# A change to a kernel

A Trainium2 kernel in raw Bass. Each change is traced through the code before it is run; then its result is given, and at the end why.

## The inputs

From the reference program:

~~~python
D_MODEL = 1024
BATCH = 1
SEQ = 1024
DEPTH = 2
N_MIXERS = 4
BLOCK = 128
CONV_K = 4
ROPE_THETA = 10000.0
EPS = 1e-6
LN_EPS = 1e-5
DEEPNORM_ALPHA = (2 * DEPTH) ** 0.25
DEEPNORM_BETA = (8 * DEPTH) ** -0.25
GDN_HEADS = 8
GDN_DK = 128
GDN_DV = 128
GDN_CHUNK = 64
GDN_QK = GDN_HEADS * GDN_DK
GDN_V = GDN_HEADS * GDN_DV
GDN_CONV = 2 * GDN_QK + GDN_V
GDN_IN = GDN_CONV + GDN_V + 2 * GDN_HEADS
SWA_HEADS = 16
SWA_KV_HEADS = 2
SWA_HD = 64
SWA_WINDOW = 128
SWA_Q = SWA_HEADS * SWA_HD
SWA_KV = SWA_KV_HEADS * SWA_HD
SWA_IN = SWA_Q + 2 * SWA_KV + SWA_Q
FOX_HEADS = 16
FOX_HD = 64
FOX_W = FOX_HEADS * FOX_HD
FOX_IN = 4 * FOX_W + FOX_HEADS
MLSTM_HEADS = 8
MLSTM_DQK = 64
MLSTM_DV = 128
MLSTM_CHUNK = 64
MLSTM_QKW = MLSTM_HEADS * MLSTM_DQK
MLSTM_V = MLSTM_HEADS * MLSTM_DV
MLSTM_IN = 2 * MLSTM_QKW + 3 * MLSTM_V + 2 * MLSTM_HEADS
kernel_name = "hybrid_interleaved_gdn_swa_fox_mlstm"
~~~

The reference program's inputs, by name, type and shape:

~~~text
x: float32 [1, 1024, 1024]
a_w_in: float32 [1, 1024, 4112]
a_conv: float32 [1, 4, 3072]
a_a_log: float32 [1, 8]
a_dt_bias: float32 [1, 8]
a_norm_g: float32 [1, 128]
a_w_out: float32 [1, 1024, 1024]
b_w_in: float32 [1, 1024, 2304]
b_sinks: float32 [1, 16]
b_w_out: float32 [1, 1024, 1024]
c_w_in: float32 [0, 1024, 4112]
c_f_bias: float32 [0, 16]
c_q_norm: float32 [0, 64]
c_k_norm: float32 [0, 64]
c_w_out: float32 [0, 1024, 1024]
d_w_in: float32 [0, 1024, 4112]
d_conv: float32 [0, 4, 1024]
d_gate_bias: float32 [0, 16]
d_norm_g: float32 [0, 128]
d_w_out: float32 [0, 1024, 1024]
ln_g: float32 [2, 1024]
ln_b: float32 [2, 1024]
~~~

## The kernel

This version passes the check below. Parts that the changes do not touch are left out, as marked.

~~~python
from contextlib import ExitStack
import numpy as np
import concourse.bass as bass
from concourse import mybir
F32 = mybir.dt.float32
F32R = mybir.dt.float32r
ALU = mybir.AluOpType
ACT = mybir.ActivationFunctionType
P = 128
SEQ = 1024
DM = 1024
NT = SEQ // P
NK = DM // P
HALF = 512
ALPHA = float(4 ** 0.25)
EPS = 1e-6
LN_EPS = 1e-5
NEG = -1e30
GH = 8
CONV_K = 4
QKV_TILES = 3 * GH
TILES = QKV_TILES + GH
GDN_IN = 4112
GATE_COL = 128 * TILES
QKV_GROUPS = 2 * QKV_TILES
SH = 16
HD = 64
KVH = 2
SWA_Z0 = 1280
SCALE = HD ** -0.5
UNITS = SH // 4 * NT
WR = 10
SLICES = 3 * NK
PASSES = 3
GROUP = NK * PASSES
STEP = 6
AT_OUT = (0.11, 0.12, 0.14)
AT_TOKEN, AT_TOKEN_STEP = (0.16, 0.22), 0.014
AT_MATRIX, AT_MATRIX_STEP = 0.28, 0.018
AT_INVERSE, AT_INVERSE_STEP = 0.45, 0.02
AT_SCAN, AT_SCAN_STEP = 0.55, 0.023
LAST_INVERSE, LAST_SCAN, LAST_SCAN_STEP = 0.18, 0.28, 0.028
def plan(p):
    if p < GH:
        groups = list(range(6 * p, 6 * p + 6))
    elif p < GH + 2:
        groups = list(range(QKV_GROUPS + GH * (p - GH), QKV_GROUPS + GH * (p - GH + 1)))
    else:
        groups = []
    last = 2 * TILES - 2
    events = []
    for i, g in enumerate(groups):
        t0 = GROUP * i
        for q in range(0, GROUP, STEP):
            events.append((t0 + q, 0, ("mm", g, q)))
        end = t0 + GROUP - 0.5
        events.append((end, 1, ("end", g, 0)))
        if g % 2 == 0 and g // 2 + 1 < TILES:
            events.append((t0 + 4, 1, ("weights", g // 2 + 1, 0)))
            if g // 2 + 2 < TILES:
                events.append((t0 + 16, 1, ("fetch", g // 2 + 2, 0)))
        if g % 2 == 0 and g // 2 + 1 < TILES:
            events.append((t0 + 9, 1, ("low", g // 2 + 1, 0)))
        for k in range(5 if g < QKV_GROUPS else 2):
            if g < last:
                events.append((end + 0.2 + k * 4.2, 2, ("piece", g, k)))
            elif k == 0:
                events.append((end + 0.2, 2, ("piece", g, k)))
    span = GROUP * max(len(groups), 1)
    slots = []
    if 0 <= p - 3 < GH:
        slots += [(AT_OUT[0], ("OF", 0)), (AT_OUT[1], ("OS", 0)), (AT_OUT[2], ("OT", 0))]
    if 0 <= p - 1 < GH:
        for i in range(2):
            slots += [(AT_TOKEN[i], ("T", i))]
            slots += [(AT_TOKEN[i] + AT_TOKEN_STEP * (q + 0.5), ("TA", 4 * i + q)) for q in range(4)]
        slots += [(AT_MATRIX + AT_MATRIX_STEP * c, ("M", c)) for c in range(NT + 1)]
    for r in (p - 3, p - 2):
        if 0 <= r < GH:
            inverse, scan, step = (AT_INVERSE, AT_SCAN, AT_SCAN_STEP) if r < GH - 1 else \
                                  (LAST_INVERSE, LAST_SCAN, LAST_SCAN_STEP)
            items = [(inverse + AT_INVERSE_STEP * i, ("L", i - 1) if i else ("X", 0)) for i in range(5)]
            items += [(scan + step * (3 * c + i), ("ABC"[i], c)) for c in range(NT) for i in range(3)]
            shift = p - 2 - r
            slots += [(at - shift, (n, c, r)) for at, (n, c) in items if 0 <= at - shift < 1]
    for at, item in slots:
        events.append((at * span, 3, (item + (0,))[:3]))
    events.sort(key=lambda e: (e[0], e[1]))
    out = [e[2] for e in events]
    if p == GH + 2:
        out += [("piece", last, 1), ("piece", last + 1, 1)]
    return out
PLANS = [plan(p) for p in range(GH + 3)]
class Link:
    def __init__(self, eng, sem):
        self.eng, self.sem, self.n = eng, sem, 0
    def next(self, ins):
        ins.then_inc(self.sem, 1)
        self.n += 1
    def wait(self):
        self.eng.wait_ge(self.sem, self.n)
def hybrid_trunk(nc, x, a_w_in, a_conv, a_a_log, a_dt_bias, a_norm_g, a_w_out, b_w_in, b_sinks, b_w_out,
# ... lines 103 to 106 left out
    blocks_in = nc.dram_tensor("blocks_in", [2, NT * 4, 32, 32], F32).ap()
    blocks_out = nc.dram_tensor("blocks_out", [2, NT * 4, 32, 32], F32).ap()
    ctx = ExitStack()
    with ctx:
        def sem(name):
            return ctx.enter_context(nc.semaphore(name))
        def sbuf(stack, name, shape, dt=F32):
            return stack.enter_context(nc.sbuf_tensor(name, shape, dt))
        ps = ctx.enter_context(nc.psum_tensor("ps", [P, 8, HALF], F32))
# ... lines 116 to 122 left out
        vT = sbuf(st, "vT", [P, SEQ])
        k_dec = [sbuf(st, f"k_dec{i}", [P, NT, P]) for i in range(2)]
        v_tok = [sbuf(st, f"v_tok{i}", [P, NT, P]) for i in range(2)]
        aT = [sbuf(st, f"aT{i}", [P, NT, P]) for i in range(2)]
        nT = [sbuf(st, f"nT{i}", [P, NT, P]) for i in range(2)]
# ... lines 128 to 142 left out
        decay = [sbuf(st, f"decay{i}", [P, P]) for i in range(2)]
        blocks = sbuf(st, "blocks", [32, 32, 32])
        rank1 = sbuf(st, "rank1", [32, 256])
        tri = sbuf(st, "tri", [P, P])
        causal = sbuf(st, "causal", [P, P])
        sc = {n: sbuf(st, "sc_" + n, [P, GH, NT]) for n in
              ("beta", "g", "gc", "exp", "nexp", "kdec", "elast", "ssk", "ssq", "cj", "ncj", "rk", "aq", "sso")}
        bias2 = sbuf(st, "bias2", [P, 2, GH])
        convw = sbuf(st, "convw", [P, CONV_K, QKV_TILES])
        norm_g = sbuf(st, "norm_g", [P, 1])
        sq_junk = sbuf(st, "sq_junk", [P, 2, P])
        sso_junk = sbuf(st, "sso_junk", [P, 2, P])
        gates = vT[0:16, :]
        conv_rows = qT[0][0:CONV_K, :]
        gt = conv[:, :].rearrange("p (a h c) -> p a h c", a=8, h=GH)
        st.close()
        st = ExitStack()
# ... lines 160 to 208 left out
        s_wlo = sem("s_wlo")
        s_group = sem("s_group")
        s_gev = sem("s_gev")
        s_gtr = sem("s_gtr")
        s_gd = sem("s_gd")
        s_ga = sem("s_ga")
        s_gc = sem("s_gc")
        s_halo = sem("s_halo")
        s_evac = sem("s_evac")
        s_tap = sem("s_tap")
        s_th = sem("s_th")
        s_silu = sem("s_silu")
        s_zth = sem("s_zth")
        s_zt = sem("s_zt")
        s_gated = sem("s_gated")
        s_dve = sem("s_dve")
        s_act = sem("s_act")
        s_tr = sem("s_tr")
        s_sq = sem("s_sq")
        s_tev = sem("s_tev")
        s_ak = sem("s_ak")
        s_rk = sem("s_rk")
        s_vs = sem("s_vs")
        s_gcr = sem("s_gcr")
        s_dp = sem("s_dp")
        s_dt = sem("s_dt")
        s_kk = sem("s_kk")
        s_m = sem("s_m")
        s_pin = sem("s_pin")
        s_pb = sem("s_pb")
        s_pool = sem("s_pool")
        s_inv = sem("s_inv")
        s_pout = sem("s_pout")
        s_xt = sem("s_xt")
        s_xr = sem("s_xr")
# ... lines 244 to 252 left out
        s_su = sem("s_su")
        s_av = sem("s_av")
        s_state = sem("s_state")
        s_o = sem("s_o")
        s_sso = sem("s_sso")
        s_of = sem("s_of")
        s_fs = sem("s_fs")
        s_oscaled = sem("s_oscaled")
        s_ot = sem("s_ot")
        s_otev = sem("s_otev")
        s_out = sem("s_out")
        L = []
# ... lines 265 to 301 left out
        def bank_free(eng, g):
            if g < 0:
                eng.wait_ge(s_gev, g + 3)
            elif g < QKV_GROUPS:
                eng.wait_ge(s_evac, g + 1)
            else:
                eng.wait_ge(s_zt, g - QKV_GROUPS + 1)
        def channel_tile(w):
            return (w % 3) * GH + w // 3 if w < QKV_TILES else w
        @block.sync
        def _(sp):
# ... lines 313 to 319 left out
            for h in range(GH):
# ... lines 321 to 324 left out
                sp.wait_ge(s_pin, 64 * (h + 1))
                sp.dma_start(blocks[:, :, :], blocks_in[h % 2]).then_inc(s_pb, 16)
                sp.wait_ge(s_inv, h + 1)
                sp.dma_start(blocks_out[h % 2], blocks[:, :, :]).then_inc(s_pout, 16)
                sp.wait_ge(s_pout, 16 * (h + 1))
                if h:
# ... lines 331 to 336 left out
            def out_stage(i):
                s = L[i]
                if i == 0:
                    sp.wait_ge(s_gated, 2 * GH)
                else:
                    sp.wait_ge(s_bg, NK)
# ... lines 343 to 382 left out
        def _(pool):
# ... lines 384 to 399 left out
            for h in range(GH):
                pool.wait_ge(s_pb, 16 * (h + 1))
                for m in range(30, 0, -1):
# ... lines 403 to 408 left out
                    inner.wait()
                flat = blocks[:, :, :].rearrange("p a b -> p (a b)")
                pool.memset(flat[:, 0:1024:33], 1.0).then_inc(s_inv, 1)
            if stop == 0:
# ... lines 413 to 427 left out
        def _(pe):
# ... lines 429 to 446 left out
            def project(g, q):
                w, b = g // 2, g % 2
                if q == 0:
                    pe.wait_ge(s_whi, w + 2)
                    pe.wait_ge(s_wlo, w + 2)
                    if g >= 0:
                        bank_free(pe, g - 2)
                for i in range(q, q + STEP):
                    k, j = i // PASSES, i % PASSES
                    lhs = (w_hi, w_hi, w_lo)[j][w % 2]
                    rhs = (act_hi, act_lo, act_hi)[j]
                    mm = pe.matmul(ps[:, g % 2, :], lhs[:, k, :], rhs[:, k, HALF * b:HALF * (b + 1)],
                                   start=(i == 0), stop=(i == GROUP - 1))
                if q + STEP == GROUP:
                    mm.then_inc(s_group, 1)
            for g in (-2, -1):
                for q in range(0, GROUP, STEP):
                    project(g, q)
            pe.wait_ge(s_gev, 2)
# ... lines 466 to 468 left out
            pe.wait_ge(s_gd, 3)
            g_all = sc["g"][:, :, :].rearrange("p h c -> p (h c)")
            pe.matmul(ps[:, 3, 128:192], tri[:, :], g_all, start=True, stop=True)
            pe.matmul(ps[:, 3, 192:256], tri[:, P - 1:P].broadcast_to([P, P]), g_all,
                      start=True, stop=True).then_inc(s_gc, 1)
            def token_major(h, i):
                if i == 0:
                    pe.wait_ge(s_silu, 6 * (h + 1))
                    if h >= 1:
                        pe.wait_ge(s_m, NT * h)
                    if h >= 2:
                        pe.wait_ge(s_xl, 2 * (h - 1))
                        pe.wait_ge(s_otev, 2 * (h - 1))
                if 2 * h + i > 0:
                    pe.wait_ge(s_tev, 2 * h + i)
                for bank, src in ((6, qT[h % 3]), (7, kT[h % 3]), (5, vT)):
                    for c in range(4):
                        mm = pe.transpose(ps[:, bank, c * P:(c + 1) * P],
                                          src[:, (4 * i + c) * P:(4 * i + c + 1) * P], ident[:, :])
                mm.then_inc(s_tr, 1)
            def scores(h, c):
                if c == 0:
                    pe.wait_ge(s_tev, 2 * h + 2)
                else:
                    pe.wait_ge(s_dp, NT * h + c)
                pe.matmul(ps[:, 7, 0:P], sc["g"][:, h, c:c + 1].broadcast_to([P, P]), tri[:, :],
                          start=True, stop=True).then_inc(s_gcr, 1)
                if c >= 2:
                    pe.wait_ge(s_m, NT * h + c - 1)
                bank = 5 + c % 2
                cut = slice(c * P, (c + 1) * P)
                pe.matmul(ps[:, bank, 0:P], kT[h % 3][:, cut], kT[h % 3][:, cut], start=True, stop=True)
                pe.matmul(ps[:, bank, P:2 * P], kT[h % 3][:, cut], qT[h % 3][:, cut],
                          start=True, stop=True).then_inc(s_kk, 1)
            def level(h, i):
                n = nT[h % 2]
                if i == 0:
                    pe.wait_ge(s_xr, h + 1)
                    pe.wait_ge(s_m, NT * min(h + 2, GH))
                    if h >= 1:
                        pe.wait_ge(s_otev, 2 * h)
# ... lines 510 to 535 left out
            def with_state(h, c):
                if c == 0:
                    return
                cut = slice(c * P, (c + 1) * P)
                pe.wait_ge(s_state, 7 * h + c)
                pe.wait_ge(s_o, NT * h + c)
                pe.matmul(ps[:, 2, 0:P], kT[h % 3][:, cut], state[:, :], start=True, stop=True).then_inc(s_ks, 1)
                if 7 * h + c - 1 > 0:
                    pe.wait_ge(s_oq, 7 * h + c - 1)
                pe.matmul(ps[:, 3, 0:P], qT[h % 3][:, cut], state[:, :], start=True, stop=True).then_inc(s_qs, 1)
            def solve(h, c):
                if c == 0:
                    pe.wait_ge(s_xl, 2 * h + 2)
                    pe.wait_ge(s_vs, h + 1)
                    rhs = v_tok[h % 2][:, 0, :]
                else:
                    pe.wait_ge(s_resid, 7 * h + c)
                    rhs = resid[:, :]
                if 7 * h + c > 0:
                    pe.wait_ge(s_oq, 7 * h + c)
                pe.matmul(ps[:, 3, P:2 * P], xT[:, c, :], rhs, start=True, stop=True).then_inc(s_y, 1)
            def update(h, c):
                pe.wait_ge(s_vnew, NT * h + c + 1)
                if c == 0 and h >= 1:
                    pe.wait_ge(s_o, NT * h)
                if c < NT - 1:
                    pe.matmul(ps[:, 4, 0:P], k_dec[h % 2][:, c, :], v_new[:, :], start=True, stop=True)\
                      .then_inc(s_su, 1)
                pe.matmul(ps[:, 2, P:2 * P], aT[h % 2][:, c, :], v_new[:, :], start=True, stop=True)\
                  .then_inc(s_av, 1)
            def transpose_out(h):
                pe.wait_ge(s_oscaled, h + 1)
                pe.wait_ge(s_m, NT * min(h + 2, GH))
                for b in range(2):
                    for c in range(4):
                        mm = pe.transpose(ps[:, 5 + b, c * P:(c + 1) * P], o_tok[:, 4 * b + c, :], ident[:, :])
                    mm.then_inc(s_ot, 1)
# ... lines 573 to 592 left out
                def turn(t):
                    pe.wait_ge(s["ln"], t + 1)
                    for b in range(2):
                        n = 2 * t + b
                        if n >= 4:
                            pe.wait_ge(s["xlo"], n - 3)
                        for k in range(4):
                            mm = pe.transpose(ps[:, 4 + n % 4, k * P:(k + 1) * P],
                                              tok[:, t, (4 * b + k) * P:(4 * b + k + 1) * P], ident[:, :])
                        mm.then_inc(s["xtr"], 1)
# ... lines 603 to 641 left out
            def turn_tokens(n):
                pe.wait_ge(q_rope, n + 1)
                if n >= 2:
                    pe.wait_ge(q_tev, n - 1)
                for c in range(2 if n < NT else 4):
                    mm = pe.transpose(ps[:, 2 + n % 2, c * P:(c + 1) * P], qr[:, n % 2, c * P:(c + 1) * P], ident[:, :])
                mm.then_inc(q_tr, 1)
# ... lines 649 to 655 left out
            def logits(u):
                jj, n = u // NT, u % NT
                if u >= 1:
                    pe.wait_ge(s_logit, u)
                for i in range(4):
                    r = 64 * (i % 2)
                    mm = pe.matmul(ps[:, 2 + i % 2, 256 * (i // 2):256 * (i // 2 + 1)],
                                   bT[r:r + 64, 2 * jj + i // 2, n * P:(n + 1) * P],
                                   kd[r:r + 64, jj // 2, n * P:(n + 2) * P], start=True, stop=True)
                mm.then_inc(s_s, 1)
# ... lines 666 to 680 left out
            def turn_probs(u):
                pe.wait_ge(s_norm, u + 1)
                for w, done in ((0, s_pe0), (1, s_pe1)):
                    if u >= 1:
                        pe.wait_ge(done, u)
                    for i in range(4):
                        mm = pe.transpose(ps[:, 4 + w, i * P:(i + 1) * P], logit[:, u % 2, i, w * P:(w + 1) * P],
                                          ident[:, :])
                    mm.then_inc(s_pt, 1)
# ... lines 690 to 712 left out
        def _(act):
            own = Link(act, s_act)
            def fetch(w):
                if w >= 0:
                    act.wait_ge(s_wlo, w + 1)
                if w < 0:
                    act.dma_start(w_raw[:, :, 0:16], wa_tiles[:, :, GATE_COL:GDN_IN]).then_inc(s_wraw, 16)
                else:
                    c0 = P * channel_tile(w)
                    act.dma_start(w_raw[:, :, :], wa_tiles[:, :, c0:c0 + P]).then_inc(s_wraw, 16)
            def high(w):
                act.wait_ge(s_wraw, 16 * (w + 2))
                if w >= 1:
                    act.wait_ge(s_group, 2 * w)
                act.activation(w_hi[w % 2][:, :, :], w_raw[:, :, :], ACT.Copy).then_inc(s_whi, 1)
            fetch(-1)
            act.wait_ge(s_const, 5)
            high(-1)
            for n in range(2 * NT):
                act.wait_ge(s_xtr, n + 1)
                t, b = n // 2, n % 2
                act.activation(act_hi[:, 4 * b:4 * b + 4, t * P:(t + 1) * P],
                               ps[:, 4 + n % 4, :].rearrange("p (k q) -> p k q", k=4), ACT.Copy).then_inc(s_xhi, 1)
                if n == 1:
                    fetch(0)
            high(0)
            fetch(1)
            for b in range(2):
                act.wait_ge(s_group, b + 1)
                act.activation(gates[:, HALF * b:HALF * (b + 1)], ps[0:16, b, :], ACT.Copy).then_inc(s_gev, 1)
            act.wait_ge(s_gd, 1)
            act.activation(gt[:, 4], gt[:, 0], ACT.Exp).then_inc(s_ga, 1)
# ... lines 745 to 750 left out
            act.activation(sc["exp"][:, :, :], sc["gc"][:, :, :], ACT.Exp).then_inc(s_ga, 1)
            act.activation(sc["kdec"][:, :, :], gt[:, 1], ACT.Exp).then_inc(s_ga, 1)
            act.activation(sc["elast"][:, :, :], gt[:, 0], ACT.Exp).then_inc(s_ga, 1)
            def evacuate(g):
                b = g % 2
                act.wait_ge(s_group, g + 3)
                if g >= QKV_GROUPS:
                    if g == QKV_GROUPS:
                        act.wait_ge(s_silu, QKV_GROUPS)
                    else:
                        act.wait_ge(s_zt, g - QKV_GROUPS)
                    act.activation(th[:, :], ps[:, b, :], ACT.Tanh, scale=0.5).then_inc(s_zth, 1)
                    return
                if g >= 2:
                    act.wait_ge(s_tap, g - 1)
                    act.wait_ge(s_halo, g // 2)
                if b:
                    act.wait_ge(s_evac, g)
                    act.activation(xs[:, 1, 0:CONV_K - 1], xs[:, 0, HALF:HALF + CONV_K - 1], ACT.Copy)\
                       .then_inc(s_halo, 1)
                act.activation(xs[:, b, CONV_K - 1:], ps[:, b, :], ACT.Copy).then_inc(s_evac, 1)
            def gate_tanh(g):
                act.wait_ge(s_tap, g + 1)
                if g:
                    act.wait_ge(s_silu, g)
                act.activation(th[:, :], conv[:, :], ACT.Tanh).then_inc(s_th, 1)
            def token_major(h, c):
                i, q = c // 4, c % 4
                if q == 0:
                    act.wait_ge(s_tr, 2 * h + i + 1)
                    if h >= 2:
                        act.wait_ge(s_av, NT * (h - 1))
                kc = ps[:, 7, q * P:(q + 1) * P]
                n = 2 * (NT * h + c)
                if n >= 2:
                    act.wait_ge(s_sq, n - 1)
                act.activation(sq_junk[:, 0, :], ps[:, 6, q * P:(q + 1) * P], ACT.Square,
                               accum_out=sc["ssq"][:, h, c:c + 1]).then_inc(s_sq, 1)
                if n >= 2:
                    act.wait_ge(s_sq, n)
                act.activation(sq_junk[:, 1, :], kc, ACT.Square, accum_out=sc["ssk"][:, h, c:c + 1])\
                   .then_inc(s_sq, 1)
                act.activation(k_dec[h % 2][:, c, :], kc, ACT.Copy, scale=sc["kdec"][:, h, c:c + 1])
                if q == 3:
                    act.activation(v_tok[h % 2][:, 4 * i:4 * i + 4, :],
                                   ps[:, 5, :].rearrange("p (c q) -> p c q", c=4), ACT.Copy).then_inc(s_tev, 1)
            def squares(h, c):
                act.wait_ge(s_o, NT * h + c + 1)
                if NT * h + c >= 2:
                    act.wait_ge(s_sso, NT * h + c - 1)
                act.activation(sso_junk[:, c % 2, :], o_tok[:, c, :], ACT.Square, accum_out=sc["sso"][:, h, c:c + 1])\
                   .then_inc(s_sso, 1)
            for p, events in enumerate(PLANS):
                h, o = p - 1, p - 3
                for kind, a, b in events:
                    r = b
                    if kind == "end":
                        evacuate(a)
                    elif kind == "piece" and a < QKV_GROUPS and b == 3:
                        gate_tanh(a)
                    elif kind == "weights":
                        high(a)
                    elif kind == "fetch":
                        fetch(a)
                    elif kind == "TA":
                        token_major(h, a)
                    elif kind == "OF":
                        act.wait_ge(s_of, o + 1)
                        act.activation(sc["sso"][:, o, :], sc["sso"][:, o, :], ACT.Sqrt).then_inc(s_fs, 1)
                    elif kind == "OT":
                        for q in range(2):
                            act.wait_ge(s_ot, 2 * o + q + 1)
                            act.activation(tok[:, o, HALF * q:HALF * (q + 1)], ps[:, 5 + q, :], ACT.Copy)\
                               .then_inc(s_otev, 1)
                    elif kind == "M":
                        if a == 1:
                            act.wait_ge(s_ak, h + 1)
                            act.activation(sc["rk"][:, h, :], sc["rk"][:, h, :], ACT.Sqrt).then_inc(s_rk, 1)
                        if a < NT:
                            act.wait_ge(s_dp, NT * h + a + 1)
                            act.activation(decay[a % 2][:, :], decay[a % 2][:, :], ACT.Exp).then_inc(s_dt, 1)
                    elif kind == "L" and a == 0:
                        act.wait_ge(s_lv, 4 * r + 1)
                        src = ps[:, 6, 0:256].rearrange("p (c j) -> p c j", c=NT)
                        act.activation(uT[32:64, :, 0:32], src[32:64], ACT.Copy)
                        act.activation(uT[96:128, :, 0:32], src[96:128], ACT.Copy).then_inc(s_ut, 1)
                    elif kind == "L" and a == 2:
                        act.wait_ge(s_lv, 4 * r + 3)
                        act.activation(uT[64:128, :, :], ps[64:128, 6, :].rearrange("p (c j) -> p c j", c=NT),
                                       ACT.Copy).then_inc(s_ut, 1)
                    elif kind == "A" and a >= 1:
                        act.wait_ge(s_qs, 7 * r + a)
                        act.activation(q_state[:, :], ps[:, 3, 0:P], ACT.Copy, scale=sc["exp"][:, r, a:a + 1])\
                           .then_inc(s_oq, 1)
                        squares(r, a - 1)
                    elif kind == "B":
                        act.wait_ge(s_y, NT * r + a + 1)
                        act.activation(v_new[:, :], ps[:, 3, P:2 * P], ACT.Copy, scale=sc["cj"][:, r, a:a + 1])\
                           .then_inc(s_vnew, 1)
                    elif kind == "C" and a == NT - 1:
                        squares(r, a)
            def out_stage(i):
# ... lines 853 to 858 left out
                for k in range(NK):
                    if i == 0:
                        act.wait_ge(s_gated, 2 * (k + 1))
                    else:
                        act.wait_ge(s_bg, k + 1)
                    act.activation(act_hi[:, k, :], src[:, k, :], ACT.Copy).then_inc(s["ohi"], 1)
                    if k == 0:
                        act.wait_ge((s_gated, s_bg)[i], (2 * GH, NK)[i])
                    act.wait_ge(s["wr"][k % 2], 16 * (k // 2 + 1))
                    act.activation(wo_hi[:, k, :], wo_raw[:, k % 2, :], ACT.Copy).then_inc(s["wohi"], 1)
                def high_x(t):
                    for b in range(2):
                        n = 2 * t + b
                        act.wait_ge(s["xtr"], n + 1)
                        act.activation(act_hi[:, 4 * b:4 * b + 4, t * P:(t + 1) * P],
                                       ps[:, 4 + n % 4, :].rearrange("p (k q) -> p k q", k=4), ACT.Copy)\
                           .then_inc(s["xhi"], 1)
                for t in range(NT):
                    act.wait_ge(s["st"], t + 1)
                    act.activation(mv[:, t % 2, 3:4], mv[:, t % 2, 2:3], ACT.Sqrt).then_inc(s["sqrt"], 1)
                    if i == 0 and t >= 1:
                        high_x(t - 1)
# ... lines 881 to 886 left out
            def high_slice(n):
                w = 256 if n < NK else HALF
                act.wait_ge(q_raw[n % 2], 16 * (n // 2 + 1))
                if n >= WR:
                    act.wait_ge(q_group, NT * ((n - WR) // NK + 1))
                act.activation(ws_hi[:, n % WR, 0:w], ws_raw[:, n % 2, 0:w], ACT.Copy).then_inc(q_hi, 1)
            for n in range(WR):
                high_slice(n)
# ... lines 895 to 908 left out
            def high_gate(j):
                act.wait_ge(z_rawd, 16 * (j + 1))
                if j >= 2:
                    act.wait_ge(z_group, 2 * (j - 1))
                act.activation(z_hi[j % 2][:, :, :], z_raw[:, :, :], ACT.Copy).then_inc(z_his, 1)
            high_gate(0)
            for u in range(UNITS + 2):
# ... lines 916 to 928 left out
                if u < UNITS and u % 2:
                    g = u // 2
                    act.wait_ge(z_group, g + 1)
                    if g:
                        act.wait_ge(z_t, g)
                    act.activation(zt[:, :], ps[:, g % 2, :], ACT.Tanh, scale=0.5).then_inc(z_th, 1)
                if u % 4 == 1 and u // 4 + 1 < NK:
                    high_gate(u // 4 + 1)
            out_stage(1)
        @block.vector
        def _(dve):
            own = Link(dve, s_dve)
            def low(w):
                dve.wait_ge(s_whi, w + 2)
                dve.tensor_tensor(w_lo[w % 2][:, :, :], w_raw[:, :, :], w_hi[w % 2][:, :, :].bitcast(F32),
                                  ALU.subtract).then_inc(s_wlo, 1)
# ... lines 945 to 958 left out
            own.next(dve.tensor_tensor(gt[:, 1], lg[:, GH:2 * GH, :],
                                       bias2[:, 0, :].unsqueeze(2).broadcast_to([P, GH, NT]), ALU.add))
            dve.tensor_scalar(gt[:, 0], lg[:, 0:GH, :], -1.0, 80.0, ALU.mult, ALU.min).then_inc(s_gd, 1)
            own.wait()
            own.next(dve.tensor_scalar(gt[:, 2], gt[:, 1], -1.0, None, ALU.mult))
            own.wait()
            dve.tensor_tensor(gt[:, 3], gt[:, 1], gt[:, 2], ALU.min).then_inc(s_gd, 1)
            dve.wait_ge(s_ga, 3)
            own.next(dve.scalar_tensor_tensor(gt[:, 2], gt[:, 1], 0.0, gt[:, 6], ALU.max, ALU.add))
            own.next(dve.tensor_scalar(gt[:, 7], gt[:, 4], 1.0, None, ALU.add))
            own.wait()
            dve.scalar_tensor_tensor(sc["g"][:, :, :], gt[:, 2], -1.0,
                                     bias2[:, 1, :].unsqueeze(2).broadcast_to([P, GH, NT]), ALU.mult, ALU.mult)\
               .then_inc(s_gd, 1)
            own.next(dve.reciprocal(sc["beta"][:, :, :], gt[:, 7]))
            dve.wait_ge(s_gc, 1)
            gcp = ps[:, 3, 128:192].rearrange("p (h c) -> p h c", h=GH)
            glp = ps[:, 3, 192:256].rearrange("p (h c) -> p h c", h=GH)
            dve.tensor_copy(sc["gc"][:, :, :], gcp).then_inc(s_gd, 1)
            dve.tensor_copy(gt[:, 0], glp).then_inc(s_gd, 1)
# ... lines 979 to 983 left out
            def piece(g, k):
                w, b = g // 2, g % 2
                if g >= QKV_GROUPS:
                    zacc = xs[:, b, CONV_K - 1:]
                    z = g - QKV_GROUPS
                    if k == 0:
                        dve.wait_ge(s_zth, z + 1)
                        dve.wait_ge(s_tap, QKV_GROUPS)
                        if z >= 2:
                            dve.wait_ge(s_gated, z - 1)
                        dve.scalar_tensor_tensor(zacc, th[:, :], 1.0, ps[:, b, :], ALU.add, ALU.mult).then_inc(s_zt, 1)
                    else:
                        dve.wait_ge(s_zt, z + 1)
# ... lines 997 to 1010 left out
                elif k < CONV_K:
                    own.wait()
                    ins = dve.scalar_tensor_tensor(conv[:, :], xs[:, b, k:k + HALF], convw[:, k, tile:tile + 1], conv[:, :],
                                                   ALU.mult, ALU.add)
                    if k == CONV_K - 1:
                        ins.then_inc(s_tap, 1)
                    else:
                        own.next(ins)
                else:
                    dve.wait_ge(s_th, g + 1)
                    kind = w % 3
                    if kind == 2:
                        if h >= 1:
                            dve.wait_ge(s_tr, 2 * h)
                        dst = vT
                    else:
                        if h >= 3:
                            dve.wait_ge(s_y, NT * (h - 2))
                        dst = (qT, kT)[kind][h % 3]
                    dve.scalar_tensor_tensor(dst[:, HALF * b:HALF * (b + 1)], th[:, :], 1.0, conv[:, :],
                                             ALU.add, ALU.mult).then_inc(s_silu, 1)
            def scalars(h):
                dve.wait_ge(s_tev, 2 * h + 2)
                dve.tensor_scalar(sc["rk"][:, h, :], sc["ssk"][:, h, :], EPS, None, ALU.add).then_inc(s_ak, 1)
                dve.wait_ge(s_ak, h + 1)
                own.next(dve.tensor_scalar(sc["ssk"][:, h, :], sc["ssk"][:, h, :], EPS, None, ALU.add))
                own.wait()
                own.next(dve.reciprocal(sc["ssk"][:, h, :], sc["ssk"][:, h, :]))
                own.next(dve.tensor_scalar(sc["aq"][:, h, :], sc["ssq"][:, h, :], EPS, P * EPS, ALU.add, ALU.mult))
                own.wait()
                own.next(dve.tensor_tensor(sc["cj"][:, h, :], sc["ssk"][:, h, :], sc["beta"][:, h, :], ALU.mult))
                own.wait()
                own.next(dve.tensor_scalar(sc["ncj"][:, h, :], sc["cj"][:, h, :], -1.0, None, ALU.mult))
            def exponents(h, c):
                dve.wait_ge(s_gcr, NT * h + c + 1)
                if NT * h + c >= 2:
                    dve.wait_ge(s_m, NT * h + c - 1)
                dve.scalar_tensor_tensor(decay[c % 2][:, :], ps[:, 7, 0:P], sc["gc"][:, h, c:c + 1], causal[:, :],
                                         ALU.subtract, ALU.min).then_inc(s_dp, 1)
            def matrices(h, c):
                dve.wait_ge(s_dt, NT * h + c + 1)
                dve.wait_ge(s_kk, NT * h + c + 1)
                bank = 5 + c % 2
                if c == 0:
                    own.wait()
                own.next(dve.scalar_tensor_tensor(nT[h % 2][:, c, :], ps[:, bank, 0:P], sc["ncj"][:, h, c:c + 1],
                                                  decay[c % 2][:, :], ALU.mult, ALU.mult))
                dve.tensor_tensor(aT[h % 2][:, c, :], ps[:, bank, P:2 * P], decay[c % 2][:, :], ALU.mult)\
                   .then_inc(s_m, 1)
            for p, events in enumerate(PLANS):
                h, o = p - 1, p - 3
                for kind, a, b in events:
                    r = b
                    if kind == "piece":
                        piece(a, b)
                    elif kind == "low":
                        low(a)
                    elif kind == "OF":
                        dve.wait_ge(s_sso, NT * (o + 1))
                        dve.scalar_tensor_tensor(sc["sso"][:, o, :], sc["sso"][:, o, :], 1.0 / P, sc["aq"][:, o, :],
                                                 ALU.mult, ALU.add).then_inc(s_of, 1)
                    elif kind == "OS":
                        dve.wait_ge(s_fs, o + 1)
                        own.next(dve.reciprocal(sc["aq"][:, o, :], sc["sso"][:, o, :]))
                        own.wait()
                        dve.tensor_tensor(o_tok[:, :, :], o_tok[:, :, :],
                                          sc["aq"][:, o, :].unsqueeze(2).broadcast_to([P, NT, P]), ALU.mult)\
                           .then_inc(s_oscaled, 1)
                    elif kind == "M":
                        if a == 0:
                            scalars(h)
                        if a < NT:
                            exponents(h, a)
                        if a >= 1:
                            matrices(h, a - 1)
                        if a == NT:
                            dve.wait_ge(s_rk, h + 1)
                            dve.tensor_tensor(v_tok[h % 2][:, :, :], v_tok[h % 2][:, :, :],
                                              sc["rk"][:, h, :].unsqueeze(2).broadcast_to([P, NT, P]), ALU.mult)\
                               .then_inc(s_vs, 1)
                    elif kind == "X":
                        dve.wait_ge(s_xt, 64 * (r + 1))
                        if r >= 1:
                            dve.wait_ge(s_ot, 2 * r)
                        dve.memset(xr[0:32, :, 32:64], 0.0)
                        dve.transpose(xr[0:32, :, 0:32], xT[0:32, :, 0:32])
                        dve.transpose(xr[32:64, :, 32:64], xT[32:64, :, 32:64])
                        dve.transpose(xr[64:96, :, 0:32], xT[64:96, :, 64:96]).then_inc(s_xr, 1)
                    elif kind == "L" and a == 1:
                        dve.wait_ge(s_lv, 4 * r + 2)
                        src = ps[:, 7, 0:256].rearrange("p (c j) -> p c j", c=NT)
                        dve.tensor_copy(xT[0:32, :, 32:64], src[0:32])
                        dve.tensor_copy(xT[64:96, :, 96:128], src[64:96])
                        dve.tensor_copy(xr[32:64, :, 0:32], src[32:64]).then_inc(s_xl, 1)
                    elif kind == "L" and a == 3:
# ... lines 1106 to 1108 left out
                    elif kind == "A" and a >= 1:
                        dve.wait_ge(s_ks, 7 * r + a)
                        if a == 1:
                            dve.wait_ge(s_vs, r + 1)
                        dve.scalar_tensor_tensor(resid[:, :], ps[:, 2, 0:P], sc["nexp"][:, r, a:a + 1],
                                                 v_tok[r % 2][:, a, :], ALU.mult, ALU.add).then_inc(s_resid, 1)
                    elif kind == "C":
                        if a < NT - 1:
# ... lines 1117 to 1119 left out
                            else:
                                dve.wait_ge(s_state, 7 * r + a)
                                dve.scalar_tensor_tensor(state[:, :], state[:, :], sc["elast"][:, r, a:a + 1],
                                                         ps[:, 4, 0:P], ALU.mult, ALU.add).then_inc(s_state, 1)
                        dve.wait_ge(s_av, NT * r + a + 1)
                        if a == 0:
                            dve.tensor_copy(o_tok[:, 0, :], ps[:, 2, P:2 * P]).then_inc(s_o, 1)
                        else:
                            dve.wait_ge(s_oq, 7 * r + a)
                            dve.tensor_tensor(o_tok[:, a, :], ps[:, 2, P:2 * P], q_state[:, :], ALU.add)\
                               .then_inc(s_o, 1)
            def out_stage(i):
# ... lines 1132 to 1141 left out
                def low_x(t):
                    for b in range(2):
                        n = 2 * t + b
                        dve.wait_ge(s["xhi"], n + 1)
                        cut = (slice(None), slice(4 * b, 4 * b + 4), slice(t * P, (t + 1) * P))
                        dve.tensor_tensor(act_lo[cut], ps[:, 4 + n % 4, :].rearrange("p (k q) -> p k q", k=4),
                                          act_hi[cut].bitcast(F32), ALU.subtract).then_inc(s["xlo"], 1)
                dve.wait_ge(s["params"], 32)
                for t in range(NT):
# ... lines 1151 to 1159 left out
                    for half in range(2):
                        cut = slice(HALF * half, HALF * (half + 1))
                        dve.scalar_tensor_tensor(yr[:, q, cut], x_old[:, cut], ALPHA, ps[:, 2 * q + half, :],
                                                 ALU.mult, ALU.add).then_inc(s["yev"], 1)
                    for half in range(2):
                        dve.wait_ge(s["yev"], 2 * t + half + 1)
# ... lines 1166 to 1168 left out
                    own.wait()
                    dve.tensor_scalar(mv[:, q, 2:3], mv[:, q, 1:2], LN_EPS, None, ALU.add).then_inc(s["st"], 1)
                    dve.wait_ge(s["sqrt"], t + 1)
                    own.next(dve.reciprocal(mv[:, q, 3:4], mv[:, q, 3:4]))
# ... lines 1173 to 1178 left out
                    dst = tok[:, t, :] if i == 0 else yr[:, q, :]
                    dve.tensor_tensor(dst, yr[:, q, :], lnb[:, :], ALU.add).then_inc(s["ln"], 1)
                    if i == 0 and t >= 1:
                        low_x(t - 1)
# ... lines 1183 to 1188 left out
            def low_slice(n):
                w = 256 if n < NK else HALF
                dve.wait_ge(q_hi, n + 1)
                dve.tensor_tensor(ws_lo[:, n % WR, 0:w], ws_raw[:, n % 2, 0:w], ws_hi[:, n % WR, 0:w].bitcast(F32),
                                  ALU.subtract).then_inc(q_lo, 1)
# ... lines 1194 to 1196 left out
            for n in range(3 * NT):
# ... lines 1198 to 1220 left out
                if bl == 0:
                    dst = qr[:, n % 2, 0:2 * w].rearrange("p (h e d) -> p h e d", h=KVH, e=2)
                    own.next(dve.tensor_tensor(dst[:, :, 0, :], a, b, ALU.add))
                    dve.tensor_tensor(dst[:, :, 1, :], a, b, ALU.add).then_inc(q_rope, 1)
                else:
                    dve.tensor_tensor(qr[:, n % 2, :].rearrange("p (h d) -> p h d", h=heads), a, b, ALU.add)\
                       .then_inc(q_rope, 1)
            def low_gate(j):
                dve.wait_ge(z_his, j + 1)
                dve.tensor_tensor(z_lo[j % 2][:, :, :], z_raw[:, :, :], z_hi[j % 2][:, :, :].bitcast(F32),
                                  ALU.subtract).then_inc(z_los, 1)
            low_gate(0)
            dve.wait_ge(q_c, 6)
            for u in range(UNITS + 2):
# ... lines 1235 to 1290 left out
                if u < UNITS and u % 2:
# ... lines 1292 to 1296 left out
                    dve.scalar_tensor_tensor(zg[:, j % 2, HALF * b:HALF * (b + 1)], zt[:, :], 1.0, ps[:, g % 2, :],
                                             ALU.add, ALU.mult).then_inc(z_t, 1)
                if u % 4 == 1 and u // 4 + 1 < NK:
                    low_gate(u // 4 + 1)
            out_stage(1)
_INS = ["x", "a_w_in", "a_conv", "a_a_log", "a_dt_bias", "a_norm_g", "a_w_out", "b_w_in", "b_sinks", "b_w_out",
        "ln_g", "ln_b"]
def rope_tables():
    half = HD // 2
    inv = np.float32(10000.0) ** (-np.arange(half, dtype=np.float32) / np.float32(half))
    ang = np.arange(SEQ, dtype=np.float32)[:, None] * inv[None, :]
    cos, sin = np.cos(ang), np.sin(ang)
    return (np.concatenate([cos, cos], axis=1).astype(np.float32),
            np.concatenate([-sin, sin], axis=1).astype(np.float32))
def kernel(**inputs):
# ... lines 1312 to 1317 left out
    for name, a in named:
        arrays[f"in_{name}"] = a
        args.append(nc.dram_tensor(f"in_{name}", a.shape, mybir.dt.from_np(a.dtype), kind="ExternalInput").ap())
    args.append(nc.dram_tensor("out_0", (1, SEQ, DM), F32, kind="ExternalOutput").ap())
# ... lines 1322 to 1325 left out
~~~

## The check

Each version is built for the chip and then run in the instruction-level simulator with its race detector on. The run must end, and the outputs must be finite and agree with the reference within bounds. A version can fail by a data race, a semaphore race, a deadlock, NaN or inf, wrong values, a read of memory that it has not written, or a refusal by the build. The simulator fills memory that was never written with NaN and refuses most reads of bytes that still belong to an earlier tile. The race detector takes semaphore waits and drains, with what follows from them, as order. Queue order serves between TensorE's matmuls and transposes, except in the row-tile case below; on another engine it does not order a compute instruction's write after an earlier compute instruction's read, whatever the distance. It also counts as data races, when nothing orders them, two engines on one PSUM bank and 32-partition quadrant, reads included; two matmuls from different row tiles of one tiling mode into one bank and quadrant; and two Pool instructions in which different Q7 cores both read or both write the same 16 partitions, the cores being counted from each operand's start partition. A wait on an engine's compute instruction covers its earlier compute instructions. Most reads of SBUF or PSUM bytes last written under another tensor's name are refused, padding included.

## Change 1, to the kernel above

~~~diff
--- before.py
+++ after.py
@@ -33,13 +33,13 @@
 SLICES = 3 * NK
 PASSES = 3
 GROUP = NK * PASSES
-STEP = 6
-AT_OUT = (0.11, 0.12, 0.14)
-AT_TOKEN, AT_TOKEN_STEP = (0.16, 0.22), 0.014
-AT_MATRIX, AT_MATRIX_STEP = 0.28, 0.018
-AT_INVERSE, AT_INVERSE_STEP = 0.45, 0.02
-AT_SCAN, AT_SCAN_STEP = 0.55, 0.023
-LAST_INVERSE, LAST_SCAN, LAST_SCAN_STEP = 0.18, 0.28, 0.028
+STEP = 3
+AT_ROOTS, AT_SCALE, AT_OUT = 0.175, 0.185, 0.2
+AT_TOKEN = (0.215, 0.25)
+AT_MATRIX, AT_MATRIX_STEP = 0.29, 0.02
+AT_BLOCKS, AT_INVERSE, AT_INVERSE_STEP = 0.4, 0.465, 0.02
+AT_SCAN, AT_SCAN_STEP = 0.54, 0.026
+LAST_BLOCKS, LAST_INVERSE, LAST_SCAN, LAST_SCAN_STEP = 0.21, 0.23, 0.32, 0.028
 def plan(p):
     if p < GH:
         groups = list(range(6 * p, 6 * p + 6))
@@ -68,18 +68,20 @@
                 events.append((end + 0.2, 2, ("piece", g, k)))
     span = GROUP * max(len(groups), 1)
     slots = []
+    if 0 <= p - 3 < GH or 0 <= p - 2 < GH:
+        slots += [(AT_ROOTS, ("OF", 0))]
     if 0 <= p - 3 < GH:
-        slots += [(AT_OUT[0], ("OF", 0)), (AT_OUT[1], ("OS", 0)), (AT_OUT[2], ("OT", 0))]
+        slots += [(AT_SCALE, ("OS", 0)), (AT_OUT, ("OT", 0))]
+    if 0 <= p - 2 < GH:
+        slots += [(AT_SCALE, ("VS", 0))]
     if 0 <= p - 1 < GH:
-        for i in range(2):
-            slots += [(AT_TOKEN[i], ("T", i))]
-            slots += [(AT_TOKEN[i] + AT_TOKEN_STEP * (q + 0.5), ("TA", 4 * i + q)) for q in range(4)]
+        slots += [(AT_TOKEN[i], ("T", i)) for i in range(2)]
         slots += [(AT_MATRIX + AT_MATRIX_STEP * c, ("M", c)) for c in range(NT + 1)]
     for r in (p - 3, p - 2):
         if 0 <= r < GH:
-            inverse, scan, step = (AT_INVERSE, AT_SCAN, AT_SCAN_STEP) if r < GH - 1 else \
-                                  (LAST_INVERSE, LAST_SCAN, LAST_SCAN_STEP)
-            items = [(inverse + AT_INVERSE_STEP * i, ("L", i - 1) if i else ("X", 0)) for i in range(5)]
+            blocks, inverse, scan, step = (AT_BLOCKS, AT_INVERSE, AT_SCAN, AT_SCAN_STEP) if r < GH - 1 else \
+                                          (LAST_BLOCKS, LAST_INVERSE, LAST_SCAN, LAST_SCAN_STEP)
+            items = [(blocks, ("X", 0))] + [(inverse + AT_INVERSE_STEP * i, ("L", i)) for i in range(4)]
             items += [(scan + step * (3 * c + i), ("ABC"[i], c)) for c in range(NT) for i in range(3)]
             shift = p - 2 - r
             slots += [(at - shift, (n, c, r)) for at, (n, c) in items if 0 <= at - shift < 1]
@@ -221,10 +223,12 @@
         s_zth = sem("s_zth")
         s_zt = sem("s_zt")
         s_gated = sem("s_gated")
+        s_kd = sem("s_kd")
         s_dve = sem("s_dve")
         s_act = sem("s_act")
         s_tr = sem("s_tr")
         s_sq = sem("s_sq")
+        s_sk = sem("s_sk")
         s_tev = sem("s_tev")
         s_ak = sem("s_ak")
         s_rk = sem("s_rk")
@@ -481,6 +485,7 @@
                         pe.wait_ge(s_otev, 2 * (h - 1))
                 if 2 * h + i > 0:
                     pe.wait_ge(s_tev, 2 * h + i)
+                    pe.wait_ge(s_sk, 4 * (2 * h + i))
                 for bank, src in ((6, qT[h % 3]), (7, kT[h % 3]), (5, vT)):
                     for c in range(4):
                         mm = pe.transpose(ps[:, bank, c * P:(c + 1) * P],
@@ -489,6 +494,7 @@
             def scores(h, c):
                 if c == 0:
                     pe.wait_ge(s_tev, 2 * h + 2)
+                    pe.wait_ge(s_sk, NT * (h + 1))
                 else:
                     pe.wait_ge(s_dp, NT * h + c)
                 pe.matmul(ps[:, 7, 0:P], sc["g"][:, h, c:c + 1].broadcast_to([P, P]), tri[:, :],
@@ -774,26 +780,25 @@
                 if g:
                     act.wait_ge(s_silu, g)
                 act.activation(th[:, :], conv[:, :], ACT.Tanh).then_inc(s_th, 1)
-            def token_major(h, c):
-                i, q = c // 4, c % 4
-                if q == 0:
-                    act.wait_ge(s_tr, 2 * h + i + 1)
-                    if h >= 2:
-                        act.wait_ge(s_av, NT * (h - 1))
-                kc = ps[:, 7, q * P:(q + 1) * P]
-                n = 2 * (NT * h + c)
-                if n >= 2:
-                    act.wait_ge(s_sq, n - 1)
-                act.activation(sq_junk[:, 0, :], ps[:, 6, q * P:(q + 1) * P], ACT.Square,
-                               accum_out=sc["ssq"][:, h, c:c + 1]).then_inc(s_sq, 1)
-                if n >= 2:
-                    act.wait_ge(s_sq, n)
-                act.activation(sq_junk[:, 1, :], kc, ACT.Square, accum_out=sc["ssk"][:, h, c:c + 1])\
-                   .then_inc(s_sq, 1)
-                act.activation(k_dec[h % 2][:, c, :], kc, ACT.Copy, scale=sc["kdec"][:, h, c:c + 1])
-                if q == 3:
-                    act.activation(v_tok[h % 2][:, 4 * i:4 * i + 4, :],
-                                   ps[:, 5, :].rearrange("p (c q) -> p c q", c=4), ACT.Copy).then_inc(s_tev, 1)
+            def token_major(h, i):
+                act.wait_ge(s_tr, 2 * h + i + 1)
+                if h >= 2:
+                    act.wait_ge(s_av, NT * (h - 1))
+                for q in range(4):
+                    c = 4 * i + q
+                    if NT * h + c:
+                        act.wait_ge(s_sq, NT * h + c)
+                    act.activation(sq_junk[:, 0, :], ps[:, 6, q * P:(q + 1) * P], ACT.Square,
+                                   accum_out=sc["ssq"][:, h, c:c + 1]).then_inc(s_sq, 1)
+                act.activation(v_tok[h % 2][:, 4 * i:4 * i + 4, :],
+                               ps[:, 5, :].rearrange("p (c q) -> p c q", c=4), ACT.Copy).then_inc(s_tev, 1)
+                act.wait_ge(s_kd, 2 * h + i + 1)
+                for q in range(4):
+                    c = 4 * i + q
+                    if NT * h + c:
+                        act.wait_ge(s_sk, NT * h + c)
+                    act.activation(sq_junk[:, 1, :], ps[:, 7, q * P:(q + 1) * P], ACT.Square,
+                                         accum_out=sc["ssk"][:, h, c:c + 1]).then_inc(s_sk, 1)
             def squares(h, c):
                 act.wait_ge(s_o, NT * h + c + 1)
                 if NT * h + c >= 2:
@@ -812,20 +817,21 @@
                         high(a)
                     elif kind == "fetch":
                         fetch(a)
-                    elif kind == "TA":
+                    elif kind == "T":
                         token_major(h, a)
                     elif kind == "OF":
-                        act.wait_ge(s_of, o + 1)
-                        act.activation(sc["sso"][:, o, :], sc["sso"][:, o, :], ACT.Sqrt).then_inc(s_fs, 1)
+                        if o >= 0:
+                            act.wait_ge(s_of, o + 1)
+                            act.activation(sc["sso"][:, o, :], sc["sso"][:, o, :], ACT.Sqrt).then_inc(s_fs, 1)
+                        if o + 1 < GH:
+                            act.wait_ge(s_ak, o + 2)
+                            act.activation(sc["rk"][:, o + 1, :], sc["rk"][:, o + 1, :], ACT.Sqrt).then_inc(s_rk, 1)
                     elif kind == "OT":
                         for q in range(2):
                             act.wait_ge(s_ot, 2 * o + q + 1)
                             act.activation(tok[:, o, HALF * q:HALF * (q + 1)], ps[:, 5 + q, :], ACT.Copy)\
                                .then_inc(s_otev, 1)
                     elif kind == "M":
-                        if a == 1:
-                            act.wait_ge(s_ak, h + 1)
-                            act.activation(sc["rk"][:, h, :], sc["rk"][:, h, :], ACT.Sqrt).then_inc(s_rk, 1)
                         if a < NT:
                             act.wait_ge(s_dp, NT * h + a + 1)
                             act.activation(decay[a % 2][:, :], decay[a % 2][:, :], ACT.Exp).then_inc(s_dt, 1)
@@ -1030,7 +1036,7 @@
                     dve.scalar_tensor_tensor(dst[:, HALF * b:HALF * (b + 1)], th[:, :], 1.0, conv[:, :],
                                              ALU.add, ALU.mult).then_inc(s_silu, 1)
             def scalars(h):
-                dve.wait_ge(s_tev, 2 * h + 2)
+                dve.wait_ge(s_sk, NT * (h + 1))
                 dve.tensor_scalar(sc["rk"][:, h, :], sc["ssk"][:, h, :], EPS, None, ALU.add).then_inc(s_ak, 1)
                 dve.wait_ge(s_ak, h + 1)
                 own.next(dve.tensor_scalar(sc["ssk"][:, h, :], sc["ssk"][:, h, :], EPS, None, ALU.add))
@@ -1066,9 +1072,24 @@
                     elif kind == "low":
                         low(a)
                     elif kind == "OF":
-                        dve.wait_ge(s_sso, NT * (o + 1))
-                        dve.scalar_tensor_tensor(sc["sso"][:, o, :], sc["sso"][:, o, :], 1.0 / P, sc["aq"][:, o, :],
-                                                 ALU.mult, ALU.add).then_inc(s_of, 1)
+                        if o >= 0:
+                            dve.wait_ge(s_sso, NT * (o + 1))
+                            dve.scalar_tensor_tensor(sc["sso"][:, o, :], sc["sso"][:, o, :], 1.0 / P,
+                                                     sc["aq"][:, o, :], ALU.mult, ALU.add).then_inc(s_of, 1)
+                    elif kind == "T":
+                        dve.wait_ge(s_tr, 2 * h + a + 1)
+                        if h >= 2:
+                            dve.wait_ge(s_av, NT * (h - 1))
+                        dve.tensor_tensor(k_dec[h % 2][:, 4 * a:4 * a + 4, :],
+                                          ps[:, 7, :].rearrange("p (c q) -> p c q", c=4),
+                                          sc["kdec"][:, h, 4 * a:4 * a + 4].unsqueeze(2).broadcast_to([P, 4, P]),
+                                          ALU.mult).then_inc(s_kd, 1)
+                    elif kind == "VS":
+                        v = p - 2
+                        dve.wait_ge(s_rk, v + 1)
+                        dve.tensor_tensor(v_tok[v % 2][:, :, :], v_tok[v % 2][:, :, :],
+                                          sc["rk"][:, v, :].unsqueeze(2).broadcast_to([P, NT, P]), ALU.mult)\
+                           .then_inc(s_vs, 1)
                     elif kind == "OS":
                         dve.wait_ge(s_fs, o + 1)
                         own.next(dve.reciprocal(sc["aq"][:, o, :], sc["sso"][:, o, :]))
@@ -1083,11 +1104,6 @@
                             exponents(h, a)
                         if a >= 1:
                             matrices(h, a - 1)
-                        if a == NT:
-                            dve.wait_ge(s_rk, h + 1)
-                            dve.tensor_tensor(v_tok[h % 2][:, :, :], v_tok[h % 2][:, :, :],
-                                              sc["rk"][:, h, :].unsqueeze(2).broadcast_to([P, NT, P]), ALU.mult)\
-                               .then_inc(s_vs, 1)
                     elif kind == "X":
                         dve.wait_ge(s_xt, 64 * (r + 1))
                         if r >= 1:
~~~

### Trace

1. Hunks in order.
   - Constants: STEP 6 to 3, and new event times.
   - `plan`: OF now exists for p = 2..10; OS and OT keep p-3; a new VS serves p-2; TA is gone; X has its own time.
   - Semaphores: `s_kd` and `s_sk` are new.
   - PE `token_major` and `scores`: `s_sk` waits added (banks 5, 6, 7).
   - ACT `token_major`: per half; `k_dec` writes removed; `sq_junk`, ssq, ssk and `v_tok` reordered.
   - ACT dispatch: T, plus OF with the rk square root moved in from M.
   - DVE `scalars`: wait moved to `s_sk`.
   - DVE dispatch: OF guarded; T writes `k_dec` from bank 7; VS scales `v_tok`; the scaling in M is removed.

2. STEP = 3. `range(0, 24, 3)` ends at q = 21, and `q + STEP == GROUP` gives 24, so `s_group` still rises once per group. Start is at i = 0 and stop at i = 23. The last mm sits at t0+21, before "end" at t0+23.5. The two gate groups use the same loop. Any use of STEP in `project_tokens` or `project_gate` is left out.

3. Can the event times make engines wait in a cycle? PE, ACT and DVE walk one list, so each wait among them should point to an earlier event, or to the same event with a one-way chain.
   - Ordinary plan: scan spill ends at 0.54 + 0.026·23 − 1 = 0.138. OF follows at 0.175, OS and VS at 0.185, OT at 0.2, T at 0.215 and 0.25, M from 0.29 to 0.45, X at 0.4, L from 0.465 to 0.525, scan from 0.54.
   - DVE OF waits `s_sso` NT·(o+1), whose last squares come from C 7 at 0.138. This is earlier.
   - PE T waits `s_otev` 2(h−1). For plan 3, h = 2, that is 2, supplied by OT of o = 0 at 0.2 in the same plan.
   - `level(h,0)` waits `s_m` NT·(h+2). `matrices(h+1,7)` is at 0.45 and L 0 at 0.465, so it is in front.

4. X now falls among the M events. For r = 1, plan 3, X waits `s_ot` 2, and OT of o = 0 is at 0.2. It also waits `s_xt` 128. That comes from SP and Pool work on head r's matrices, made in plan r+1; some SP lines are left out. The printed chain `s_pin`, `s_pb`, `s_inv`, `s_pout` needs no later M event. X touches `xr` and `xT` and no PSUM, so standing before M 6 raises no bank question. Earlier PE reads of `xr` in level r−1 precede the OT whose `s_ot` X waits for.

5. Last head, r = 7, plan 9: X at 0.21 follows OT of o = 6 at 0.2, which meets `s_ot` 14. L 0 at 0.23 needs `s_otev` 14 from that same OT on ACT. L 3 at 0.29 precedes scan at 0.32, which ends at 0.964. Head 6's spill ends at 0.138. The order holds there too.

6. OF at both ends.
   - Plan 2: o = −1, so DVE does nothing, and ACT waits `s_ak` 1, from `scalars(0)` in plan 1. It increments `s_rk` to 1, and VS with v = 0 waits for 1.
   - Plan 5: o = 2; ACT waits `s_of` 3, then `s_ak` 4, and VS v = 3 waits `s_rk` 4.
   - Plan 9: rk of head 7 brings `s_rk` to 8.
   - Plan 10: `o + 1 < GH` is false, and VS is absent since p−2 = 8.

   Each square root happens once. Within 0.185, OS is listed before VS; neither waits on the other.

7. T within one event: PE increments `s_tr`; DVE waits for it and increments `s_kd`; ACT waits both. Counts for h = 0, i = 0: `s_tr` 1, `s_kd` 1, `s_tev` 1, `s_sk` 4. PE T 1 then waits `s_tev` 1 and `s_sk` 4·1 = 4. For h = 3, i = 1: `s_tr` 8, `s_kd` 8, and PE needed `s_sk` 28, which is 24 + 4. For h = 7 the final `s_sk` is 64, equal to NT·(h+1) in `scores` and `scalars`. ACT's self-waits at (h,c) ask for NT·h+c earlier increments, exactly those already issued.

8. Do DVE and ACT meet in bank 7? DVE reads `ps[:, 7, :]` while ACT reads bank 6 and then bank 5. The Trainium skill's PSUM page makes two engines on one bank and quadrant a collision, reads included. ACT touches bank 7 only after `act.wait_ge(s_kd, 2 * h + i + 1)`, which closes it. PE rewrites 5, 6 and 7 only after `s_sk`, whose instructions follow every ACT read of that half. In `scores`, `s_sk` NT·(h+1) stands before the bank 7 matmul.

9. Who writes `sc["kdec"]` before DVE first reads it? ACT does, during the gate work, with `s_ga`. Lines near that DVE wait are partly left out, but DVE `piece` with k = 4 runs `dve.wait_ge(s_th, g + 1)`. That tanh is a later ACT instruction, and it precedes every T, so the write is covered.

10. `k_dec` ownership. The write for head h waits `s_av` NT·(h−1). At h = 2 that is 8, and the last av matmul of head 0 follows the last `k_dec[0]` matmul on PE. For reads by `update`, PE has passed `s_sk`, which ACT raised after `s_kd`, so the DVE write is ordered. Operand shapes are [P,4,P] on all three; one input is PSUM and the output is SBUF fp32, within the VectorE rule of at most one PSUM tensor input.

11. Does moving the wait in `scalars` lose ssq? ssq is produced before `v_tok` and before the last ssk on ACT; a wait on `s_sk` covers those earlier instructions. `sq_junk` row 0 is rewritten under `s_sq`, row 1 under `s_sk`; they are disjoint. No printed wait uses the old count of two `s_sq` per chunk.

12. `v_tok` under VS. Head v's ACT write came in plan v+1; `s_rk` v+1 is raised by a later ACT instruction, so DVE's in-place scale follows it. Consumers, `solve` at c = 0 and `resid` at a = 1, wait `s_vs` h+1. ACT overwrites for head v+2 after `s_av` NT·(v+1), which depends on the last `v_new`, hence on `s_y`, `s_resid` and `s_vs`. The later scaling remains ahead of the scan at 0.54 or 0.32.

13. Other reuse with T later. `vT` for head h waits `s_tr` 2h; T 1 is at 0.25·144 = 36, while the first v piece with k = 4 comes at 96 + 23.5 + 0.2 + 16.8 = 136.5. `qT`/`kT` wait `s_y` NT·(h−2): the last B is at 0.112·144, about 16, and the first such piece at 40.5. Neither wait points forward.

14. Weighing: no printed line yields a fault. The riskiest new access is DVE's read of bank 7 for `k_dec` beside ACT's squares of that bank, closed by `act.wait_ge(s_kd, 2 * h + i + 1)`. Residual doubt lies in the left-out SP lines and in any hidden use of STEP. The forecast is that the version passes.

Verdict before the run: it passes the check (chance of passing: 87 in 100).

### Result

The version passed the check.

## Why change 1 passed

A near version failed with a data race:

~~~text
PsumBankConflict: PSUM bank conflict (core 0): Activation READ(ps) and the earlier DVE READ(ps) both use PSUM bank 7, partitions 0-31, and nothing orders them: the earlier instruction is DVE instruction #69 and engine Activation is only synchronized with DVE instructions through #66.
Prior Instruction I-10172 : DVE TensorTensor wait:S[s_tr]>=1 out=[dt.float32@k_dec0_set:[[1024, 128], [1, 512]]] in=[dt.float32@ps_set+3584:[[4096, 128], [1, 512]], dt.float32@sc_kdec_set:[[64, 128], [1, 4], [0, 128]]] op=AluOpType.mult  update:S[s_kd]++1
[cut]
~~~

From that version to this one (the hunks that bear on the fault; 4 others are left out):

~~~diff
--- before.py
+++ after.py
@@ -786,15 +787,17 @@
                 for q in range(4):
                     c = 4 * i + q
-                    n = 2 * (NT * h + c)
-                    if n >= 2:
-                        act.wait_ge(s_sq, n - 1)
+                    if NT * h + c:
+                        act.wait_ge(s_sq, NT * h + c)
                     act.activation(sq_junk[:, 0, :], ps[:, 6, q * P:(q + 1) * P], ACT.Square,
                                    accum_out=sc["ssq"][:, h, c:c + 1]).then_inc(s_sq, 1)
-                    if n >= 2:
-                        act.wait_ge(s_sq, n)
-                    act.activation(sq_junk[:, 1, :], ps[:, 7, q * P:(q + 1) * P], ACT.Square,
-                                   accum_out=sc["ssk"][:, h, c:c + 1]).then_inc(s_sq, 1)
                 act.activation(v_tok[h % 2][:, 4 * i:4 * i + 4, :],
                                ps[:, 5, :].rearrange("p (c q) -> p c q", c=4), ACT.Copy).then_inc(s_tev, 1)
+                act.wait_ge(s_kd, 2 * h + i + 1)
+                for q in range(4):
+                    c = 4 * i + q
+                    if NT * h + c:
+                        act.wait_ge(s_sk, NT * h + c)
+                    act.activation(sq_junk[:, 1, :], ps[:, 7, q * P:(q + 1) * P], ACT.Square,
+                                         accum_out=sc["ssk"][:, h, c:c + 1]).then_inc(s_sk, 1)
             def squares(h, c):
                 act.wait_ge(s_o, NT * h + c + 1)
~~~

The riskiest spot is bank 7. Before the change, ACT alone read it in `token_major`, for both the squares and `k_dec`. Now DVE forms `k_dec` from `ps[:, 7, :]` while ACT still squares that bank, and both start from the same `s_tr` count.

What separates them is `act.wait_ge(s_kd, 2 * h + i + 1)`. ACT does its bank 6 and bank 5 work first, and enters bank 7 only once DVE's `.then_inc(s_kd, 1)` has fired.

The near version read `ps[:, 7, q * P:(q + 1) * P]` in the first loop, with no `s_kd` wait in front. Its message names DVE TensorTensor I-10172, which waits `S[s_tr]>=1`, reads `ps_set+3584` (7 · 512, bank 7), writes `k_dec0` and raises `s_kd`. This is the first half of head 0. ACT was synchronized with DVE only through #66, while that instruction is #69. The Activation instruction is cut from the message; it is likely one of the `sq_junk[:, 1, :]` squares.

The deciding rule is in the message and on the Trainium skill's PSUM page: two engines on one bank and quadrant at once conflict, reads included. That page reports ScalarE reads against VectorE reads raising the error on trn2. This kernel's own chip behaviour is not run.

The trace in hindsight. The forecast was right. Step 8 decided it: it asked whether DVE and ACT meet in bank 7 and closed that with the `s_kd` wait, the line whose absence the near version's run shows. Step 7's counts (`s_sk` 4, 28, 64; `s_kd` 8) recount correctly, as do the times in steps 3, 5 and 13. Step 4 leaned on left-out SP lines, and step 2 left uses of STEP in hidden functions open; the pass settles these for the check only. Step 9 met a partly left-out stretch too, but rests on the printed `dve.wait_ge(s_th, g + 1)`.

To carry over. When work on a PSUM bank is split from one engine to two, check that a semaphore wait separates their accesses to that bank and quadrant, even where both only read.
